# A change to a kernel

A Trainium2 kernel in raw Bass. Each change is traced through the code before it is run; then its result is given, and at the end why.

## The inputs

From the reference program:

~~~python
D_MODEL = 1024
BATCH = 1
SEQ = 512
DEPTH = 2
N_MIXERS = 2
N_GLA = (DEPTH + 1) // 2
N_POOL = DEPTH // 2
EPS = 1e-6
D_FF = 2816
GLA_HEADS = 4
GLA_KD = D_MODEL // 2
GLA_VD = D_MODEL
GLA_DK = GLA_KD // GLA_HEADS
GLA_DV = GLA_VD // GLA_HEADS
GATE_RANK = 16
GATE_TAU = 16.0
CHUNK = 64
POOL_WINDOWS = (2, 4, 8, 16)
POOL_GROUPS = len(POOL_WINDOWS)
POOL_GC = D_MODEL // POOL_GROUPS
MEM_LEN = 256
X_HEADS = 4
X_DH = D_MODEL // X_HEADS
kernel_name = "hybrid_gla_pool_macaron_memxattn"
_drawn_inputs = setup_inputs
def setup_inputs(seed: int = 0) -> dict:
    key = jax.random.key(seed)
    ks = iter(jax.random.split(key, 40))
    def nrm(shape, fan_in):
        return jax.random.normal(next(ks), shape, jnp.float32) * (fan_in ** -0.5)
    def gain(shape):
        return 1.0 + 0.02 * jax.random.normal(next(ks), shape, jnp.float32)
    def small(shape):
        return 0.01 * jax.random.normal(next(ks), shape, jnp.float32)
    D = D_MODEL
    return {
        "x": jax.random.normal(next(ks), (BATCH, SEQ, D), jnp.float32),
        "mem": jax.random.normal(next(ks), (BATCH, MEM_LEN, D), jnp.float32),
        "n_ffn1": gain((DEPTH, D)),
        "ffn1_w_gu": nrm((DEPTH, D, 2 * D_FF), D),
        "ffn1_w_down": nrm((DEPTH, D_FF, D), D_FF),
        "n_mix": gain((DEPTH, D)),
        "gla_w_in": nrm((N_GLA, D, 2 * GLA_KD + 2 * GLA_VD), D),
        "gla_w_g1": nrm((N_GLA, D, GATE_RANK), D),
        "gla_w_g2": nrm((N_GLA, GATE_RANK, GLA_KD), GATE_RANK),
        "gla_b_g": small((N_GLA, GLA_KD)),
        "gla_onorm": gain((N_GLA, GLA_DV)),
        "gla_w_out": nrm((N_GLA, GLA_VD, D), GLA_VD),
        "pool_w": nrm((N_POOL, POOL_GROUPS, POOL_GC, POOL_GC), POOL_GC),
        "pool_b": small((N_POOL, POOL_GROUPS, POOL_GC)),
        "pool_scale": gain((N_POOL, D)),
        "n_xattn": gain((DEPTH, D)),
        "n_mem": gain((DEPTH, D)),
        "x_w_q": nrm((DEPTH, D, D), D),
        "x_w_kv": nrm((DEPTH, D, 2 * D), D),
        "x_w_o": nrm((DEPTH, D, D), D),
        "n_ffn2": gain((DEPTH, D)),
        "ffn2_w_gu": nrm((DEPTH, D, 2 * D_FF), D),
        "ffn2_w_down": nrm((DEPTH, D_FF, D), D_FF),
        "n_final": gain((D,)),
    }
def setup_inputs(seed=0):
    import zlib
    import numpy as np
    out = dict(_drawn_inputs(seed))
    spreads = {}
    factors = {'n_ffn1': 4.032,
     'gla_b_g': 8.0,
     'gla_onorm': 5.109,
     'pool_b': 8.0,
     'pool_scale': 19.359,
     'n_xattn': 8.0,
     'n_mem': 8.0,
     'n_ffn2': 6.351,
     'n_final': 8.442}
    for name, (base, spread) in spreads.items():
        noise = np.random.default_rng([zlib.crc32(name.encode()), seed]).standard_normal(out[name].shape)
        drawn = base * np.exp(spread * noise) if base else spread * noise
        out[name] = __import__('jax').numpy.asarray(drawn.astype(out[name].dtype))
    for name, factor in factors.items():
        out[name] = (out[name] * factor).astype(out[name].dtype)
    return out
~~~

## The kernel

This version passes the check below. Parts that the changes do not touch are left out, as marked.

~~~python
from collections import namedtuple
from contextlib import ExitStack
import concourse.bass as bass
from concourse import mybir
F32 = mybir.dt.float32
F32R = mybir.dt.float32r
I32 = mybir.dt.int32
ALU = mybir.AluOpType
ACT = mybir.ActivationFunctionType
AX_X = mybir.AxisListType.X
P = 128
KB = 1024
def trunk(nc, io, out):
    _, SEQ, D = io.x.shape
    MEM = io.mem.shape[1]
    D_FF = io.ffn1_w_down.shape[1]
    T = SEQ // P
# ... lines 18 to 26 left out
    MT = MEM // P
# ... lines 28 to 33 left out
    at, slot_end, slot_rows = {}, [], []
# ... lines 35 to 37 left out
        at[name] = Place(len(slot_end), placed["parts"], placed["outs"])
# ... lines 39 to 46 left out
        for pair in range(C // 2):
            for g, (_, rows) in enumerate(GROUPS):
                place(("down", n, pair, g), 2, 2 if g == len(GROUPS) - 1 else 0, rows)
    def place_cross_keys(i):
        for pair in range(4):
# ... lines 52 to 59 stand in the diff
    def place_cross(i):
        for kind, *which in CROSS_ORDER[i]:
            if kind == "xv":
                place_value(i, *which)
            else:
                place((kind, i, *which), 2, 2, 0 if kind == "pv" else C)
        for pair in range(4):
# ... lines 67 to 80 left out
        for pair in range(4):
# ... lines 82 to 87 left out
        for pair in range(2):
# ... lines 89 to 101 left out
    LAST = 8
    H_BASE = {0: 0, 1: 8, 2: 16, 3: 24, 4: 32, 6: 40, 7: 48}
    ctx = ExitStack()
    with ctx:
# ... lines 106 to 110 left out
        with ExitStack() as early:
            early.enter_context(nc.sbuf_tensor("below_mem_tok", [P, C // 2, SEQ], F32))
            mem_tok = early.enter_context(nc.sbuf_tensor("mem_tok", [P, MT, D], F32))
            early.enter_context(nc.sbuf_tensor("below_mem_blocks", [P, C // 2, SEQ], F32))
            mem_blocks = early.enter_context(nc.sbuf_tensor("mem_blocks", [P, MT, D], F32))
        h_hi, h_lo = sb("h_hi", [P, C, SEQ], F32R), sb("h_lo", [P, C, SEQ], F32R)
# ... lines 117 to 122 stand in the diff
        rms_tok = sb("rms_tok", [P, T])
        acc = sb("acc", [P, SEQ])
# ... lines 125 to 153 left out
        def region(name, offset, shape, dt=F32):
            with ExitStack() as e:
                if offset:
                    e.enter_context(nc.sbuf_tensor(f"below_{name}", [P, offset // 4], F32))
                return e.enter_context(nc.sbuf_tensor(name, shape, dt))
# ... lines 159 to 181 left out
        qk_hi, qk_lo = region("qk_hi", 68 * KB, [P, 2, SEQ], F32R), region("qk_lo", 72 * KB, [P, 2, SEQ], F32R)
        qin_hi, qin_lo = region("qin_hi", 80 * KB, [P, SEQ], F32R), region("qin_lo", 82 * KB, [P, SEQ], F32R)
# ... lines 184 to 189 stand in the diff
        pT_hi, pT_lo = region("pT_hi", 16 * KB, [P, MT, SEQ], F32R), region("pT_lo", 20 * KB, [P, MT, SEQ], F32R)
        xv_hi, xv_lo = region("xv_hi", 40 * KB, [P, MT, D], F32R), region("xv_lo", 48 * KB, [P, MT, D], F32R)
        m_hi, m_lo = region("m_hi", 28 * KB, [P, C, MEM], F32R), region("m_lo", 72 * KB, [P, C, MEM], F32R)
        mem_norm = ((m_hi, m_lo), tuple(h[:, C // 2:, :].rearrange("p a (b n) -> p (a b) n", n=MEM) for h in (h_hi, h_lo)))
        pT_odd_hi = region("pT_odd_hi", 24 * KB, [P, MT, SEQ], F32R)
        pT_odd_lo = region("pT_odd_lo", 36 * KB, [P, MT, SEQ], F32R)
# ... lines 196 to 203 stand in the diff
        sums = region("sums", 8 * KB + 512, [P, 2, 2, PAD + SEQ])
        means = (sums[:, 0], sums[:, 1])
# ... lines 206 to 215 left out
        names = """first_loaded first_cols_done vec_loaded gates_loaded identity_ready consts_ready mask_ready
# ... lines 217 to 223 left out
                kst_hi_ready kst_lo_ready at_zeroed at_ready at_hi_ready at_lo_ready kv_done s_ready s_hi_ready
# ... lines 225 to 227 left out
                sum_inverted p_ready p_transposed pT_hi_ready pT_lo_ready xo_hi_ready
                pads_zeroed counts_ready shift_ready up_ready window_ready mean_ready
                p_hi_ready p_lo_ready
# ... lines 231 to 237 stand in the diff
        first_w_loaded = [sem(f"first_w_loaded{r}") for r in range(5)]
        block = ctx.enter_context(nc.Block())
# ... lines 240 to 242 left out
        def x_final(f, m):
            if f in X_OUT:
                return sig.evacuated, at[X_OUT[f]].out + m + 1
            return sig.x_ready, C * X_COUNTED.index(f) + m + 1
# ... lines 247 to 253 stand in the diff
        HALF = SEQ // 2
        OUT_BANK = (4, 6, *FREE_BANK, *LAST_BANK, 5, 4)
# ... lines 256 to 361 left out
        def _(pool):
# ... lines 363 to 395 left out
            def add_squares(f):
                for m in range(C - 2 if f == LAST else C):
                    pool.wait_ge(sig.sq_ready, C * (f - 1) + m + 1)
                    if m == 0:
# ... lines 400 to 403 left out
                        nc.gpsimd.tensor_copy(acc[:], sq[:, 0, :]).then_inc(sig.sq_added, 1)
                    else:
                        pool.wait_ge(sig.sq_added, C * (f - 1) + m)
# ... lines 407 to 419 stand in the diff
            row = 0
            pool.wait_ge(sig.h_ready, C)
            for vec in rows:
                pool.dma_start(vec_rows[row:row + vec.shape[0], :], vec).then_inc(sig.vec_loaded, 16)
                row += vec.shape[0]
            pool.dma_start(g1[:], io.gla_w_g1[0].rearrange("(k p) r -> p k r", p=P)).then_inc(sig.gates_loaded, 16)
            for part in range(6):
                pool.dma_start(g2[part * RANK:(part + 1) * RANK, :], io.gla_w_g2[0]).then_inc(sig.gates_loaded, 16)
            pool.wait_ge(sig.part_done, at[("down", 0, 0, 0)].part)
# ... lines 429 to 438 stand in the diff
            pool.dma_start(mem_cols[0][:], mem_scratch.rearrange("(c p) t -> p c t", p=P)).then_inc(sig.mem_loaded, 16)
            add_squares(2)
# ... lines 441 to 443 left out
            pool.wait_ge(sig.part_done, at[("gu", 1, 0)].part)
# ... lines 445 to 454 left out
        def _(pe):
# ... lines 456 to 462 left out
            def project(name, right, nrows=C, k0=0, feed=None, n=SEQ, middle=None, new=None, within=None):
                w = at[name].slot
                pe.wait_ge(sig.w_lo_ready, w + 1)
                if feed is not None:
                    banks = [chunk_bank(at[name].out + c) for c in range(2)]
                    for kk in range(nrows):
                        pe.wait_ge(sig.h_ready, H_BASE[feed] + kk + 1)
                        for c in range(2):
                            last = three_products(ps[:, banks[c], :], weights(w % 2, kk, c),
                                                  (right[0][:, kk, :], right[1][:, kk, :]), kk == 0, kk == nrows - 1)
                            if kk == nrows - 1:
                                last.then_inc(sig.part_done, 1)
                    norm(feed)
                    return
                for c in range(2):
# ... lines 478 to 486 left out
                    last.then_inc(sig.part_done, 1)
                    if middle is not None and c == 0:
                        middle()
            def project_wide(name, outs, half, left, tiles):
# ... lines 491 to 493 left out
                for tt in range(tiles):
# ... lines 495 to 501 left out
                    last.then_inc(sig.part_done, 1)
            def project_values(i, pair, half):
                project_wide(("xv", i, pair, half), ("xv", i, pair, 1), half, mem_norm[i], MT)
            def gate_logits(kk):
                if kk != 3:
                    return
# ... lines 508 to 514 stand in the diff
                        .then_inc(sig.z_done, 1)
            def norm(f):
# ... lines 517 to 519 left out
                if f in SUM_FEEDS:
                    pe.wait_ge(sig.acc_lo_ready, SUM_FEEDS.index(f) + 1)
# ... lines 522 to 528 left out
            def last_norm(half):
                pe.wait_ge(sig.sq_added, C * LAST - 1)
                pe.wait_ge(sig.half_sq, half + 1)
                for n in range(2):
                    ts = slice((2 * half + n) * P, (2 * half + n + 1) * P)
                    to = ps[:, (5, 7)[half], n:n + 1]
# ... lines 535 to 537 left out
            def last_chunk():
                k0, nrows = GROUPS[-1]
                w = at[("down", 3, C // 2 - 1, 2)].slot
                for half in range(2):
                    hs = slice(half * HALF, (half + 1) * HALF)
                    bank = (LAST_BANK[1], 7)[half]
                    if half == 0:
                        pe.wait_ge(sig.half_taken, 1)
# ... lines 546 to 716 left out
            def gla_transpose(h):
# ... lines 718 to 720 left out
                for c in range(2):
# ... lines 722 to 725 left out
                    last.then_inc(sig.part_done, 1)
# ... lines 727 to 729 left out
            def scores(i, h):
                n = HEADS * i + h
                pe.wait_ge(sig.evacuated, at[("xq", i, h)].out + 2)
                if h >= 2:
                    pe.wait_ge(sig.exp_done, T * (n - 1))
                else:
                    pe.wait_ge(sig.tok_ready, TOK_FEEDS.index(4 * i + 2) + 1)
# ... lines 737 to 744 left out
            def transpose_p(i, h):
                n = HEADS * i + h
                pe.wait_ge(sig.p_ready, n + 1)
                for mt in range(MT):
                    for tt in range(T):
                        last = nc.tensor.transpose(ps[:, 4 + 2 * (h % 2) + mt, tt * P:(tt + 1) * P],
                                                   p_tok[:, h, tt, mt * P:(mt + 1) * P], ident[:])
                last.then_inc(sig.p_transposed, 1)
# ... lines 753 to 759 stand in the diff
                    vs = slice(h * DH + c * P, h * DH + (c + 1) * P)
                    for mt in range(MT):
                        last = three_products(ps[:, bank, :], (xv_hi[:, mt, vs], xv_lo[:, mt, vs]),
                                              (right[0][:, mt, :], right[1][:, mt, :]), mt == 0, mt == MT - 1)
                    last.then_inc(sig.part_done, 1)
            def cross(i):
                hh = (h_hi, h_lo)
                project(("xq", i, 0), hh, feed=4 * i + 2)
                project(("xq", i, 1), hh, middle=lambda: scores(i, 0))
                project(("xq", i, 2), hh, middle=lambda: scores(i, 1))
                if i == 0:
                    project(("xq", 0, 3), hh, middle=lambda: scores(0, 2))
                    project_values(0, 0, 0)
# ... lines 773 to 780 stand in the diff
                else:
                    project(("xq", 1, 3), hh, middle=lambda: scores(1, 2))
# ... lines 783 to 791 left out
            def first_cross_out():
# ... lines 793 to 795 left out
                def accumulate(c, kks):
                    for kk in kks:
                        if kk % 2 == 0:
                            pe.wait_ge(sig.evacuated, at[("pv", 1, kk // 2)].out + 2)
# ... lines 800 to 807 left out
                for c in range(2):
                    accumulate(c, (6, 7)).then_inc(sig.part_done, 1)
# ... lines 810 to 830 left out
            def window_means(m):
# ... lines 832 to 836 left out
                for tt in range(T):
                    hi, lo = xt_hi[:, g, tt, ms], xt_lo[:, g, tt, ms]
                    n = min(BAND, SEQ - tt * P)
                    to = ps[:, bank, tt * P:tt * P + n]
# ... lines 841 to 950 left out
        def _(act):
            def hi_part(out_ap, in_ap, **kw):
                return nc.scalar.activation(out_ap, in_ap, ACT.Copy, **kw)
# ... lines 954 to 958 left out
            def split_next(w):
                if w + 2 < SLOTS:
                    split_hi(w % 2, 16 * ((w + 2) // 2 + 1), slot_end[w], slot_rows[w + 2])
# ... lines 962 to 1050 left out
            def part(name, c):
# ... lines 1052 to 1061 left out
            def decayed_qk(h):
# ... lines 1063 to 1072 left out
                hi_part(qk_hi[:], e[:]).then_inc(sig.qk_hi_ready, 1)
                act.wait_ge(sig.cross_scaled, 2 * h + 2)
                hi_part(cross_hi[:], cross_qk[:]).then_inc(sig.cross_hi_ready, 1)
                act.wait_ge(sig.last_diff, h + 1)
                nc.scalar.activation(e[:, 0, :], e[:, 0, :], ACT.Exp, scale=1.0 / TAU).then_inc(sig.last_exp, 1)
            def scores_split(h):
                act.wait_ge(sig.a_done, h + 1)
                hi_part(kst_hi[:], ps[:, 4, :].rearrange("p (t d) -> p t d", t=T)).then_inc(sig.kst_hi_ready, 1)
                act.wait_ge(sig.at_ready, h + 1)
                hi_part(am_hi[:], acc[:].rearrange("p (t d) -> p t d", t=T)).then_inc(sig.at_hi_ready, 1)
            def entering_q(h):
# ... lines 1084 to 1089 left out
                hi_part(qin_hi[:], e[:, 1, :]).then_inc(sig.qin_hi_ready, 1)
            def states(h):
                for n in range(T - 1):
# ... lines 1093 to 1108 stand in the diff
                    nc.scalar.activation(sq[:].rearrange("p a (b n) -> p (a b) n", n=DV)[:, tt, :],
                                         ps[:, bank, (tt % 2) * DV:(tt % 2 + 1) * DV], ACT.Square,
# ... lines 1111 to 1114 left out
            def value_split(h):
                act.wait_ge(*transposed_taken(h))
                hi_part(o_hi[:, 2 * (h % 2):2 * (h % 2) + 2, :], u[:]).then_inc(sig.o_hi_ready, 1)
            def memory_scale():
# ... lines 1119 to 1123 left out
                act.wait_ge(sig.mem_squared, MT)
                nc.scalar.activation(mem_rms[:], mem_rms[:], ACT.Sqrt, bias=eps[:]).then_inc(sig.mem_root, 1)
                act.wait_ge(sig.mem_rms_ready, 1)
                for mt in range(MT):
                    nc.scalar.activation(mem_tok[:, mt, :], mem_tok[:, mt, :], ACT.Copy,
                                         scale=mem_rms[:, mt:mt + 1]).then_inc(sig.mem_scaled, 1)
            def memory_store():
                columns_of = mem_scratch.rearrange("(b i) t -> i b t", i=32)
                for mt in range(MT):
                    act.wait_ge(sig.blocks_ready, mt + 1)
# ... lines 1134 to 1147 left out
            def cross_keys(i, pairs):
                for pair in pairs:
                    for c in range(2):
                        bank = part(("xk", i, pair), c)
                        hi_part(xk_hi[:, 2 * pair + c, :], ps[:, bank, 0:MEM]).then_inc(sig.xk_hi_ready, 1)
                    split_next(at[("xk", i, pair)].slot)
            def pool_output(m):
                o = at["pool"].out + m
                act.wait_ge(sig.evacuated, o)
                act.wait_ge(sig.part_done, at["pool"].part + m + 1)
                if m >= 2:
                    act.wait_ge(sig.x_ready, C * X_COUNTED.index(6) + m - 1)
                nc.scalar.activation(t[:, m % 2, :], ps[:, o % 4, :], ACT.Identity, bias=pool_shift[:, m:m + 1],
                                     scale=col("pool_scale", m)).then_inc(sig.evacuated, 1)
            def band_split():
                act.wait_ge(sig.band_step, 15)
                hi_part(later_hi[:], band[:, :, 1, :]).then_inc(sig.band_hi_ready, 1)
                hi_part(first_hi[:, :, 0:BAND], band[:, :, 0, :]).then_inc(sig.band_hi_ready, 1)
                hi_part(first_hi[:, :, BAND:], band[:, :, 0, BAND - 1:BAND].broadcast_to([P, 2, SEQ - BAND]))\
                    .then_inc(sig.band_hi_ready, 1)
            def tokens(tt):
                act.wait_ge(sig.xt_transposed, tt + 1)
                act.wait_ge(sig.tok_ready, TOK_FEEDS.index(5) + 1)
                hi_part(xt_hi[:, :, tt, :], ps[:, TOKENS_BANK[tt], :].rearrange("p (g c) -> p g c", g=2),
                        scale=rms_tok[:, tt:tt + 1]).then_inc(sig.xt_hi_ready, 1)
            def window_means(m):
                act.wait_ge(sig.band_done, m // 2 * 2 - 2)
                hi_part(pt_hi[:, m - 4, :], ps[:, BAND_BANK[m - 4], :], scale=gain(5, m)).then_inc(sig.pt_hi_ready, 1)
            def pooled(g):
                act.wait_ge(sig.mean_ready, g + 1)
                hi_part(p_hi[:, 2 * g:2 * g + 2, :], means[g][:, :, PAD:PAD + SEQ]).then_inc(sig.p_hi_ready, 1)
            def softmax(i, h):
                n = HEADS * i + h
                act.wait_ge(sig.neg_max_ready, n + 1)
                for tt in range(T):
                    nc.scalar.activation(p_tok[:, h, tt, :],
# ... lines 1184 to 1198 stand in the diff
            def cross_outputs(i, h):
                for c in range(2):
                    bank = part(("pv", i, h), c)
                    hi_part(xo_hi[:, 2 * h + c, :], ps[:, bank, :]).then_inc(sig.xo_hi_ready, 1)
# ... lines 1203 to 1210 left out
            def cross_query(i, h):
                for c in range(2):
# ... lines 1213 to 1217 left out
                    hi_part(xq_hi[:, 2 * (h % 2) + c, :], ps[:, bank, :]).then_inc(sig.xq_hi_ready, 1)
                if (i, h) != (1, 3):
                    split_next(at[("xq", i, h)].slot)
            def cross(i):
# ... lines 1222 to 1225 left out
                if i == 0:
                    cross_query(0, 3)
                    p_split(0, 0)
# ... lines 1229 to 1248 stand in the diff
                    cross_outputs(1, 0)
                    p_split(1, 2)
                    softmax(1, 3)
                    cross_outputs(1, 1)
                    cross_outputs(1, 2)
                    p_split(1, 3)
                    split_next(at[("xq", 1, 3)].slot)
# ... lines 1256 to 1260 left out
            def gates_split():
                act.wait_ge(sig.gates_loaded, 112)
                hi_part(g1_hi, g1[:].unsqueeze(2).broadcast_to([P, C, 3, RANK])).then_inc(sig.g_hi_ready, 1)
                hi_part(g2_all[:], g2[:]).then_inc(sig.g_hi_ready, 1)
# ... lines 1265 to 1267 left out
            def copy_in(m):
                act.wait_ge(sig.h_ready, m + 1)
                hi_part(x[:, m, :], ps[:, IN_BANK[m], :]).then_inc(sig.x_in_act, 1)
            act.wait_ge(sig.cols_ready, 1)
            for m in range(C):
                if m in FIRST:
# ... lines 1274 to 1276 left out
                    hi_part(w_hi[:, 0, rows_now, :], raw[:, 0, rows_now, :])\
                        .then_inc(sig.first_w_hi if r < PIECES - 1 else sig.w_hi_ready, 1)
                act.wait_ge(sig.part_done, at[("in", m)].part + 1)
                hi_part(h_hi[:, m, :], ps[:, IN_BANK[m], :], scale=gain(0, m)).then_inc(sig.h_hi_ready, 1)
# ... lines 1281 to 1404 left out
        def _(dve):
            def lo_part(out_ap, value, hi):
                return nc.vector.tensor_tensor(out_ap, value, hi.bitcast(F32), ALU.subtract)
# ... lines 1408 to 1413 left out
            def split_next(w):
                if w + 2 < SLOTS:
                    split_lo(w % 2, w + 3, slot_rows[w + 2])
            def part(name, c):
# ... lines 1418 to 1528 left out
            def last_squares():
                dve.wait_ge(sig.sq_ready, C * LAST - 1)
                dve.wait_ge(sig.sq_added, C * LAST - 2)
                nc.vector.tensor_tensor(acc[:], acc[:], sq[:, 0, :], ALU.add).then_inc(sig.sq_added, 1)
            def take_half():
                dve.wait_ge(sig.half_done, 2)
                dve.wait_ge(sig.half_x, 2)
                half_residual(7, slice(0, HALF), slice(HALF, SEQ), sig.half_taken)
                dve.wait_ge(sig.half_taken, 2)
            def last_scaled(half):
                hs = slice(half * HALF, (half + 1) * HALF)
                dve.wait_ge(sig.half_sq, half + 1)
                nc.vector.tensor_scalar_mul(x[:, C - 1, hs], x[:, C - 1, hs], gain(LAST, C - 1)).then_inc(sig.y_ready, 1)
            def last_inverse(half):
                dve.wait_ge(sig.tok_root, len(TOK_FEEDS) + half)
                nc.vector.reciprocal(rms_tok[:, 2 * half:2 * half + 2], rms_tok[:, 2 * half:2 * half + 2])\
                  .then_inc(sig.tok_ready, 1)
                dve.wait_ge(sig.tok_ready, len(TOK_FEEDS) + half)
            def plain_residual(name, f, m):
                bank = part(name, m % 2)
                nc.vector.tensor_tensor(x[:, m, :], ps[:, bank, :], x[:, m, :], ALU.add).then_inc(sig.evacuated, 1)
                if f is not None:
                    feed(f, m)
            def gates_negative(pair):
                hs = slice(2 * pair, 2 * pair + 2)
                dve.wait_ge(sig.z_biased, 2 * pair + 2)
                nc.vector.scalar_tensor_tensor((u, gate[1])[pair][:], b[:, hs, :], -1.0, b[:, hs, :],
                                               ALU.mult, ALU.min)\
                  .then_inc(sig.gate_neg, 1)
            def gates_sum(pair):
                hs, ln = slice(2 * pair, 2 * pair + 2), (u, gate[1])[pair]
                dve.wait_ge(sig.gate_ln, pair + 1)
                nc.vector.scalar_tensor_tensor(ln[:], b[:, hs, :], 0.0, ln[:], ALU.min, ALU.subtract)\
                  .then_inc(sig.gate_log, 1)
# ... lines 1563 to 1569 stand in the diff
                return ap.rearrange("p (n c) -> p n c", c=chunk)
            def decayed_qk(h, meanwhile=None):
# ... lines 1572 to 1584 left out
                nc.vector.tensor_tensor(e[:, 0, :], q[:, h % 2, :], e[:, 0, :], ALU.mult).then_inc(sig.qk_scaled, 1)
                nc.vector.tensor_tensor(e[:, 1, :], k[:, h % 2, :], e[:, 1, :], ALU.mult).then_inc(sig.qk_scaled, 1)
                dve.wait_ge(sig.cross_exp, 2 * h + 2)
                for half, factor in ((0, k), (1, q)):
                    nc.vector.tensor_tensor(halves(cross_qk[:])[:, :, half, :], halves(factor[:, h % 2, :])[:, :, half, :],
                                            halves(cross_qk[:])[:, :, half, :], ALU.mult).then_inc(sig.cross_scaled, 1)
                dve.wait_ge(sig.qk_hi_ready, h + 1)
                dve.wait_ge(sig.qk_scaled, 2 * h + 2)
                lo_part(qk_lo[:], e[:], qk_hi[:]).then_inc(sig.qk_lo_ready, 1)
# ... lines 1594 to 1598 left out
                lo_part(cross_lo[:], cross_qk[:], cross_hi[:]).then_inc(sig.cross_lo_ready, 1)
                dve.wait_ge(sig.last_exp, h + 1)
                nc.vector.tensor_tensor(k[:, h % 2, :], k[:, h % 2, :], e[:, 0, :], ALU.mult).then_inc(sig.kst_ready, 1)
            def scores_split(h):
                dve.wait_ge(sig.kst_hi_ready, h + 1)
                lo_part(kst_lo[:], ps[:, 4, :].rearrange("p (t d) -> p t d", t=T), kst_hi[:])\
# ... lines 1605 to 1611 stand in the diff
                    dve.wait_ge(sig.at_lo_ready, h)
                nc.vector.copy_predicated(masked, mask[:].bitcast(I32).unsqueeze(1).broadcast_to([P, T, P]),
                                          ps[:, 5, :].rearrange("p (t d) -> p t d", t=T)).then_inc(sig.at_ready, 1)
                dve.wait_ge(sig.at_hi_ready, h + 1)
                lo_part(am_lo[:], masked, am_hi[:]).then_inc(sig.at_lo_ready, 1)
            def entering_q(h):
                dve.wait_ge(sig.in_exp, h + 1)
                nc.vector.tensor_tensor(e[:, 1, :], q[:, h % 2, :], e[:, 1, :], ALU.mult).then_inc(sig.qin_ready, 1)
                dve.wait_ge(sig.qin_hi_ready, h + 1)
                lo_part(qin_lo[:], e[:, 1, :], qin_hi[:]).then_inc(sig.qin_lo_ready, 1)
            def states(h):
                dve.wait_ge(sig.decay_ready, h + 1)
                for n in range(T - 1):
# ... lines 1625 to 1630 left out
                    else:
                        dve.wait_ge(sig.s_ready, 3 * h + n)
                        nc.vector.scalar_tensor_tensor(S[:, n % 2, :], S[:, (n - 1) % 2, :], decay[:, n:n + 1], update,
                                                       ALU.mult, ALU.add).then_inc(sig.s_ready, 1)
                    dve.wait_ge(sig.s_hi_ready, 3 * h + n + 1)
# ... lines 1636 to 1641 stand in the diff
                    scaled_lo_part(v_lo[:, :, tt, :], ps[:, bank, :].rearrange("p (h d) -> p h d", h=2),
                                   rms_tok[:, tt:tt + 1], v_hi[:, :, tt, :]).then_inc(sig.evacuated, 1)
# ... lines 1644 to 1664 left out
            def gated(h):
                dve.wait_ge(sig.part_done, at[f"t{h}"].part + 2)
                for c in range(2):
                    bank = 6 + c if h == 1 else part(f"t{h}", c)
                    dve.wait_ge(sig.r_silu, 2 * h + c + 1)
                    nc.vector.scalar_tensor_tensor(u[:, c, :], ps[:, bank, :], col("gla_onorm", c),
                                                   gate[h % 2][:, c, :],
                                                   ALU.mult, ALU.mult).then_inc(transposed_taken(h)[0], 1)
# ... lines 1673 to 1699 left out
            def evacuate_split(name, c, n, hi_sem, hi_count, lo, hi):
                bank = part(name, c)
                dve.wait_ge(hi_sem, hi_count)
                lo_part(lo, ps[:, bank, 0:n], hi).then_inc(sig.evacuated, 1)
# ... lines 1704 to 1726 left out
                last.then_inc(sig.p_ready, 1)
            def turn_blocks(i, h):
# ... lines 1729 to 1735 stand in the diff
                n = HEADS * i + h
                if (i, h) in BY_BLOCKS:
# ... lines 1738 to 1744 stand in the diff
                               xv_lo[:, mt, vs], xv_hi[:, mt, vs])
            def cross_outputs(i, h):
                for c in range(2):
                    evacuate_split(("pv", i, h), c, SEQ, sig.xo_hi_ready, C * i + 2 * h + c + 1, xo_lo[:, 2 * h + c, :],
                                   xo_hi[:, 2 * h + c, :])
# ... lines 1750 to 1772 left out
            def cross(i):
# ... lines 1774 to 1777 left out
                if i == 0:
                    cross_query(0, 3)
                    p_split(0, 0)
                    p_split(0, 1)
# ... lines 1782 to 1797 stand in the diff
                else:
                    p_split(1, 0)
                    cross_query(1, 3)
                    p_split(1, 1)
                    cross_outputs(1, 0)
# ... lines 1803 to 1814 left out
            def windows(g):
# ... lines 1816 to 1823 left out
                for n, step in enumerate(steps):
# ... lines 1825 to 1827 left out
                    nc.vector.tensor_tensor(dst[:, :, PAD:], src[:, :, PAD:], src[:, :, PAD - step:PAD + SEQ - step],
                                            ALU.add).then_inc(sig.window_ready, 1)
# ... lines 1830 to 1880 left out
            for m in range(C):
                if m in FIRST:
# ... lines 1883 to 1888 left out
                    lo_part(w_lo[:, 0, rows_now, :], raw[:, 0, rows_now, :], w_hi[:, 0, rows_now, :])\
                        .then_inc(sig.first_w_lo if r < PIECES - 1 else sig.w_lo_ready, 1)
                dve.wait_ge(sig.h_hi_ready, m + 1)
                scaled_lo_part(h_lo[:, m, :], ps[:, IN_BANK[m], :], gain(0, m), h_hi[:, m, :]).then_inc(sig.h_ready, 1)
                if m % 2 == 1 and m < C - 1:
                    nc.vector.tensor_copy(x[:, m - 1, :], ps[:, IN_BANK[m - 1], :]).then_inc(sig.x_in_dve, 1)
            dve.wait_ge(sig.first_w_hi, PIECES)
            lo_part(w_lo[:, 1, 0:C // 2, :], raw[:, 1, 0:C // 2, :], w_hi[:, 1, 0:C // 2, :])\
                .then_inc(sig.first_w_lo, 1)
            dve.wait_ge(sig.w_hi_ready, 2)
            lo_part(w_lo[:, 1, C // 2:, :], raw[:, 1, C // 2:, :], w_hi[:, 1, C // 2:, :]).then_inc(sig.w_lo_ready, 1)
            nc.vector.tensor_copy(x[:, C - 2, :], ps[:, IN_BANK[C - 2], :]).then_inc(sig.x_in_dve, 1)
            dve.wait_ge(sig.x_in_act, 4)
            dve.wait_ge(sig.x_in_dve, 4)
# ... lines 1903 to 1906 left out
            nc.vector.tensor_tensor(gt[:], ps[0:3 * GR, 6, :], rms[0:3 * GR, :], ALU.mult).then_inc(sig.gt_ready, 1)
            dve.wait_ge(sig.gt_ready, 1)
            dve.wait_ge(sig.gt_hi_ready, 1)
            lo_part(gt_all[GR:2 * GR, :], gt[GR:2 * GR, :], gt_all[GR:2 * GR, :]).then_inc(sig.gt_lo_ready, 1)
# ... lines 1911 to 1917 left out
            query_key("K0", k, 1.0, between=gates_biased, split=False)
            split_next(at["K0"].slot)
# ... lines 1920 to 1929 stand in the diff
            decayed_qk(1, lambda: output_gate(0, split=False))
            split_next(at["R0"].slot)
# ... lines 1932 to 2069 left out
~~~

## The check

Each version is built for the chip and then run in the instruction-level simulator with its race detector on. The run must end, and the outputs must be finite and agree with the reference within bounds. A version can fail by a data race, a semaphore race, a deadlock, NaN or inf, wrong values, a read of memory that it has not written, or a refusal by the build. The simulator fills memory that was never written with NaN and refuses most reads of bytes that still belong to an earlier tile.

## Change 1, to the kernel above

~~~diff
--- before.py
+++ after.py
@@ -52,8 +52,8 @@
             place(("xk", i, pair), 2, 2, C)
             if (i, pair) == (0, 1):
                 place("t3", 2, 2)
-    CROSS_ORDER = ((("xq", 0), ("xq", 1), ("xq", 2), ("xq", 3), ("xv", 0, 0), ("xv", 0, 1), ("xv", 1, 0), ("pv", 0),
-                    ("xv", 1, 1), ("pv", 1), ("pv", 2), ("pv", 3)),
+    CROSS_ORDER = ((("xq", 0), ("xq", 1), ("xq", 2), ("xq", 3), ("xv", 0, 0), ("xv", 0, 1), ("xv", 1, 0), ("xv", 1, 1),
+                    ("pv", 0), ("pv", 1), ("pv", 2), ("pv", 3)),
                    (("xq", 0), ("xq", 1), ("xq", 2), ("xq", 3), ("pv", 0), ("pv", 1), ("pv", 2), ("pv", 3)))
     def place_value(i, pair, half):
         place(("xv", i, pair, half), MT, MT * half, C)
@@ -117,6 +117,7 @@
         mem_scratch = nc.dram_tensor("mem_scratch", [D, MEM], F32).ap()
         BY_BLOCKS = ((0, 0), (0, 1), (0, 2), (0, 3), (1, 0), (1, 1))
         p_scratch = nc.dram_tensor("p_scratch", [len(BY_BLOCKS), T, MEM, P], F32).ap()
+        rms_scratch = nc.dram_tensor("rms_scratch", [T, P], F32).ap()
         raw = sb("raw", [P, 2, C, COLS])
         w_hi, w_lo = sb("w_hi", [P, 2, C, COLS], F32R), sb("w_lo", [P, 2, C, COLS], F32R)
         rms = sb("rms", [P, SEQ])
@@ -184,6 +185,7 @@
         kst_hi, kst_lo = region("kst_hi", 76 * KB, [P, T, DK], F32R), region("kst_lo", 78 * KB, [P, T, DK], F32R)
         am_hi, am_lo = region("am_hi", 84 * KB, [P, T, P], F32R), region("am_lo", 86 * KB, [P, T, P], F32R)
         e = region("e", 88 * KB, [P, 2, SEQ])
+        scan_mask = region("scan_mask", 66 * KB, [P, SEQ])
         gate = (t, region("gate_odd", 92 * KB, [P, 2, SEQ]))
         mem_cols = (region("mem_cols0", 20 * KB, [P, C, MEM]), region("mem_cols1", 88 * KB, [P, C, MEM]))
         p_tok = region("p_tok", 0, [P, HEADS, T, MEM])
@@ -196,8 +198,17 @@
         xk_hi, xk_lo = region("xk_hi", 56 * KB, [P, C, MEM], F32R), region("xk_lo", 64 * KB, [P, C, MEM], F32R)
         xq_hi, xq_lo = region("xq_hi", 80 * KB, [P, 4, SEQ], F32R), region("xq_lo", 88 * KB, [P, 4, SEQ], F32R)
         xo_hi, xo_lo = region("xo_hi", 56 * KB, [P, C, SEQ], F32R), region("xo_lo", 80 * KB, [P, C, SEQ], F32R)
-        probs_T = ((pT_hi, pT_lo), (pT_odd_hi, pT_odd_lo))
+        probs_T = ((pT_hi, pT_lo), (pT_odd_hi, pT_odd_lo), (h_hi[:, 0:2, :], h_lo[:, 0:2, :]),
+                   (h_hi[:, 2:4, :], h_lo[:, 2:4, :]))
+        STORED_BY_ACT = ((0, 3), (1, 1))
+        def p_all_stored(n):
+            by_act = sum(which in STORED_BY_ACT for which in BY_BLOCKS[:n + 1])
+            if BY_BLOCKS[n] in STORED_BY_ACT:
+                return sig.p_stored_by_act, 64 * by_act
+            return sig.p_stored, 64 * (n + 1 - by_act)
         p_blocks = sq[:].rearrange("p a n -> p (a n)")
+        def p_columns(n):
+            return p_scratch[n].rearrange("t (b i) s -> i (t b) s", i=32)
         def p_raw(h):
             return p_tok[:, h, :, :].rearrange("p t m -> p (t m)").rearrange("p (a s) -> p a s", a=MT)
         up = region("up", 0, [P, 4, PAD + SEQ])
@@ -231,7 +242,7 @@
                 y_ready y_transposed y_out_by_dve y_out_by_act stored
                 tok_inverse tok_ready
                 band_step band_hi_ready band_lo_ready xt_transposed xt_hi_ready xt_lo_ready
-                band_done pt_hi_ready pt_lo_ready half_taken half_done half_x half_sq p_blocks_ready p_stored p_loaded first_w_hi first_w_lo x_in_act x_in_dve tok_squared t1_taken"""
+                band_done pt_hi_ready pt_lo_ready half_taken half_done half_x half_sq rms_stored tok_loaded p_stored_by_act p_blocks_ready p_stored p_loaded first_w_hi first_w_lo x_in_act x_in_dve tok_squared t1_taken"""
         sig = namedtuple("Semaphores", names)(*[sem(name) for name in names.split()])
         raw_loaded = [sem("raw_loaded_even"), sem("raw_loaded_odd")]
         x_loaded = [sem(f"x_loaded{r}") for r in range(6)]
@@ -247,7 +258,7 @@
         RMS_FEEDS = (0, 1, 3, 4, 5, 7)
         SUM_FEEDS = (1, 3, 4, 7)
         SPREAD_FEEDS = (0, 5)
-        TOK_FEEDS = (0, 1, 2, 5, 6, LAST)
+        TOK_FEEDS = (0, 2, 5, 6, LAST)
         OUT_PIECES = ((0, 0), (1, 0), (0, 1), (1, 1), (2, 0), (3, 0), (2, 1), (3, 1))
         LAST_BANK = tuple((at[("down", 3, C // 2 - 1, 2)].out + c) % 4 for c in range(2))
         FREE_BANK = tuple((bank + 2) % 4 for bank in LAST_BANK)
@@ -407,13 +418,13 @@
                         nc.gpsimd.tensor_tensor(acc[:], acc[:], sq[:, m % 2, :], ALU.add).then_inc(sig.sq_added, 1)
             def turn_p(i, h):
                 n = BY_BLOCKS.index((i, h))
-                pool.wait_ge(sig.p_blocks_ready, n + 1)
-                to = p_scratch[n].rearrange("t (b i) s -> i (t b) s", i=32)
-                for a in range(4):
-                    pool.dma_start(to[:, :, 32 * a:32 * (a + 1)],
-                                   p_blocks[32 * a:32 * (a + 1), :].rearrange("i (b j) -> i b j", j=32))\
-                        .then_inc(sig.p_stored, 16)
-                pool.wait_ge(sig.p_stored, 64 * (n + 1))
+                if (i, h) not in STORED_BY_ACT:
+                    pool.wait_ge(sig.p_blocks_ready, n + 1)
+                    for a in range(4):
+                        pool.dma_start(p_columns(n)[:, :, 32 * a:32 * (a + 1)],
+                                       p_blocks[32 * a:32 * (a + 1), :].rearrange("i (b j) -> i b j", j=32))\
+                            .then_inc(sig.p_stored, 16)
+                pool.wait_ge(*p_all_stored(n))
                 for mt in range(MT):
                     pool.dma_start(p_raw(h)[:, mt, :].rearrange("p (t s) -> p t s", t=T),
                                    p_scratch[n].rearrange("t (a p) s -> a p t s", a=MT)[mt]).then_inc(sig.p_loaded, 16)
@@ -429,10 +440,16 @@
             pool.dma_start(mem_tok[:], io.mem[0].rearrange("(t p) d -> p t d", p=P)).then_inc(sig.mem_loaded, 16)
             add_squares(1)
             pool.wait_ge(sig.norm_summed, 1)
-            nc.gpsimd.memset(acc[:], 1.0).then_inc(sig.scanmask_ready, 1)
+            nc.gpsimd.memset(scan_mask[:], 1.0).then_inc(sig.scanmask_ready, 1)
             pool.wait_ge(sig.scanmask_ready, 1)
-            nc.gpsimd.memset(acc[:].rearrange("p (n c) -> p n c", c=P)[:, :, 0:1], 0.0)\
+            nc.gpsimd.memset(scan_mask[:].rearrange("p (n c) -> p n c", c=P)[:, :, 0:1], 0.0)\
               .then_inc(sig.scanmask_ready, 1)
+            nc.gpsimd.memset(acc[:], 0.0).then_inc(sig.at_zeroed, 1)
+            pool.wait_ge(sig.norm_ready, RMS_FEEDS.index(1) + 1)
+            pool.dma_start(rms_scratch.rearrange("t p -> (t p)").unsqueeze(0), rms[0:1, :]).then_inc(sig.rms_stored, 16)
+            pool.wait_ge(sig.rms_stored, 16)
+            pool.dma_start(rms_tok[:], rms_scratch.rearrange("t p -> p t"), allow_slow_non_contiguous=True)\
+                .then_inc(sig.tok_loaded, 16)
             pool.wait_ge(sig.mem_stored, MT * 4 * 16)
             pool.wait_ge(sig.qin_ready, HEADS)
             pool.wait_ge(sig.decay_ready, HEADS)
@@ -508,7 +525,6 @@
                 pe.wait_ge(sig.g_lo_ready, 2)
                 pe.wait_ge(sig.gt_lo_ready, 1)
                 pe.wait_ge(sig.norm_ready, 2)
-                pe.wait_ge(sig.tok_ready, TOK_FEEDS.index(1) + 1)
                 for h in range(HEADS):
                     hs = slice(h * DK, (h + 1) * DK)
                     nc.tensor.matmul(ps[:, 4 + h, :], g2_all[:, hs], gt_all[:], start=True, stop=True)\
@@ -753,7 +769,7 @@
             def weighted_values(i, h):
                 n = HEADS * i + h
                 pe.wait_ge(sig.pT_lo_ready, n + 1)
-                right = probs_T[h % 2]
+                right = probs_T[h]
                 pe.wait_ge(sig.evacuated, at[("xv", i, h // 2, 1)].out + MT)
                 for c in range(2):
                     bank = chunk_bank(at[("pv", i, h)].out + c)
@@ -773,8 +789,8 @@
                     scores(0, 3)
                     project_values(0, 0, 1)
                     project_values(0, 1, 0)
+                    project_values(0, 1, 1)
                     weighted_values(0, 0)
-                    project_values(0, 1, 1)
                     weighted_values(0, 1)
                     weighted_values(0, 2)
                     weighted_values(0, 3)
@@ -1093,16 +1109,20 @@
                     act.wait_ge(sig.s_ready, 3 * h + n + 1)
                     hi_part(S_hi[:, n, :], S[:, n % 2, :]).then_inc(sig.s_hi_ready, 1)
             def values(pair):
+                act.wait_ge(sig.tok_loaded, 16)
                 for tt in range(T):
                     bank = part(("V", pair, 1), tt)
                     hi_part(v_hi[:, :, tt, :], ps[:, bank, :].rearrange("p (h d) -> p h d", h=2),
                             scale=rms_tok[:, tt:tt + 1]).then_inc(sig.v_hi_ready, 1)
             def output_gate(h):
+                if h < 3:
+                    split_next(at[f"R{h}"].slot)
                 for c in range(2):
                     act.wait_ge(sig.evacuated, at[f"R{h}"].out + c + 1)
                     nc.scalar.activation(gate[h % 2][:, c, :], gate[h % 2][:, c, :], ACT.Silu)\
                       .then_inc(sig.r_silu, 1)
-                split_next(at[f"R{h}"].slot)
+                if h == 3:
+                    split_next(at["R3"].slot)
             def outputs(h):
                 for tt in range(T):
                     bank = part(f"c{h}", tt // 2)
@@ -1184,15 +1204,22 @@
                                          ps[:, 4 + 2 * (h % 2) + tt // 2, (tt % 2) * MEM:(tt % 2 + 1) * MEM],
                                          ACT.Exp, bias=sbias[:, tt:tt + 1], scale=rms_tok[:, tt:tt + 1],
                                          accum_out=ssum[:, tt:tt + 1]).then_inc(sig.exp_done, 1)
+            def store_p(i, h):
+                n = BY_BLOCKS.index((i, h))
+                act.wait_ge(sig.p_blocks_ready, n + 1)
+                for a in range(4):
+                    act.dma_start(p_columns(n)[:, :, 32 * a:32 * (a + 1)],
+                                  p_blocks[32 * a:32 * (a + 1), :].rearrange("i (b j) -> i b j", j=32))\
+                       .then_inc(sig.p_stored_by_act, 16)
             def p_split(i, h):
                 if (i, h) in BY_BLOCKS:
                     act.wait_ge(sig.p_loaded, 32 * (BY_BLOCKS.index((i, h)) + 1))
                 else:
                     act.wait_ge(sig.p_transposed, h - 1)
                 if h >= 2:
-                    act.wait_ge(sig.part_done, at[("pv", i, h - 2)].part + 2)
+                    act.wait_ge(sig.part_done, at[("xq", i, 3)].part + 2)
                 raw_p = p_raw(h) if (i, h) in BY_BLOCKS else ps[:, 4 + 2 * (h % 2):6 + 2 * (h % 2), :]
-                hi_part(probs_T[h % 2][0][:], raw_p).then_inc(sig.pT_hi_ready, 1)
+                hi_part(probs_T[h][0][:], raw_p).then_inc(sig.pT_hi_ready, 1)
             def cross_values(i, pair, mt):
                 bank = part(("xv", i, pair, 1), mt)
                 hi_part(xv_hi[:, mt, pair * 2 * DH:(pair + 1) * 2 * DH], ps[:, bank, :]).then_inc(sig.xv_hi_ready, 1)
@@ -1229,20 +1256,22 @@
                     p_split(0, 1)
                     split_next(at[("xv", 0, 0, 0)].slot)
                     softmax(0, 3)
+                    split_next(at[("xv", 0, 0, 1)].slot)
                     cross_values(0, 0, 0)
                     cross_values(0, 0, 1)
-                    split_next(at[("xv", 0, 0, 1)].slot)
+                    store_p(0, 3)
                     split_next(at[("xv", 0, 1, 0)].slot)
-                    cross_outputs(0, 0)
                     p_split(0, 2)
                     cross_values(0, 1, 0)
                     cross_values(0, 1, 1)
+                    cross_outputs(0, 0)
+                    p_split(0, 3)
                     cross_outputs(0, 1)
-                    p_split(0, 3)
                     cross_outputs(0, 2)
                     split_next(at[("xv", 0, 1, 1)].slot)
                     cross_outputs(0, 3)
                 else:
+                    store_p(1, 1)
                     p_split(1, 0)
                     cross_query(1, 3)
                     p_split(1, 1)
@@ -1563,7 +1592,7 @@
                 dve.wait_ge(sig.gate_log, pair + 1)
                 dve.wait_ge(sig.scanmask_ready, 2)
                 for c in range(2):
-                    nc.vector.tensor_tensor_scan(b[:, 2 * pair + c, :], acc[:], ln[:, c, :], 0.0, ALU.mult, ALU.add)\
+                    nc.vector.tensor_tensor_scan(b[:, 2 * pair + c, :], scan_mask[:], ln[:, c, :], 0.0, ALU.mult, ALU.add)\
                       .then_inc(sig.b_ready, 1)
                 dve.wait_ge(sig.b_ready, 2 * pair + 2)
             def by_chunk(ap, chunk):
@@ -1605,7 +1634,6 @@
                     .then_inc(sig.kst_lo_ready, 1)
                 masked = acc[:].rearrange("p (t d) -> p t d", t=T)
                 if h == 0:
-                    nc.vector.memset(acc[:], 0.0).then_inc(sig.at_zeroed, 1)
                     dve.wait_ge(sig.at_zeroed, 1)
                     dve.wait_ge(sig.mask_ready, 1)
                 else:
@@ -1636,6 +1664,7 @@
                     dve.wait_ge(sig.s_ready, 3 * h + n + 1)
                     lo_part(S_lo[:, n, :], S[:, n % 2, :], S_hi[:, n, :]).then_inc(sig.s_lo_ready, 1)
             def values(pair, tiles):
+                dve.wait_ge(sig.tok_loaded, 16)
                 for tt in tiles:
                     bank = part(("V", pair, 1), tt)
                     dve.wait_ge(sig.v_hi_ready, T * pair + tt + 1)
@@ -1729,7 +1758,7 @@
                 n = BY_BLOCKS.index((i, h))
                 dve.wait_ge(sig.p_ready, HEADS * i + h + 1)
                 if n > 0:
-                    dve.wait_ge(sig.p_stored, 64 * n)
+                    dve.wait_ge(*p_all_stored(n - 1))
                 nc.vector.transpose(p_blocks, p_tok[:, h, :, :].rearrange("p t m -> p (t m)"))\
                     .then_inc(sig.p_blocks_ready, 1)
             def p_split(i, h):
@@ -1738,7 +1767,7 @@
                     dve.wait_ge(sig.p_loaded, 32 * (BY_BLOCKS.index((i, h)) + 1))
                 dve.wait_ge(sig.pT_hi_ready, n + 1)
                 raw_p = p_raw(h) if (i, h) in BY_BLOCKS else ps[:, 4 + 2 * (h % 2):6 + 2 * (h % 2), :]
-                lo_part(probs_T[h % 2][1][:], raw_p, probs_T[h % 2][0][:]).then_inc(sig.pT_lo_ready, 1)
+                lo_part(probs_T[h][1][:], raw_p, probs_T[h][0][:]).then_inc(sig.pT_lo_ready, 1)
             def cross_values(i, pair, mt):
                 vs = slice(pair * 2 * DH, (pair + 1) * 2 * DH)
                 evacuate_split(("xv", i, pair, 1), mt, 2 * COLS, sig.xv_hi_ready, MT * (2 * i + pair) + mt + 1,
@@ -1782,16 +1811,16 @@
                     split_next(at[("xv", 0, 0, 0)].slot)
                     softmax(0, 3)
                     turn_blocks(0, 3)
+                    split_next(at[("xv", 0, 0, 1)].slot)
                     cross_values(0, 0, 0)
                     cross_values(0, 0, 1)
-                    split_next(at[("xv", 0, 0, 1)].slot)
                     split_next(at[("xv", 0, 1, 0)].slot)
-                    cross_outputs(0, 0)
                     p_split(0, 2)
                     cross_values(0, 1, 0)
                     cross_values(0, 1, 1)
+                    cross_outputs(0, 0)
+                    p_split(0, 3)
                     cross_outputs(0, 1)
-                    p_split(0, 3)
                     cross_outputs(0, 2)
                     split_next(at[("xv", 0, 1, 1)].slot)
                     cross_outputs(0, 3)
@@ -1920,10 +1949,9 @@
             gates_sum(0)
             decayed_qk(0)
             split_next(at["V", 0, 0].slot)
-            values(0, (0, 1))
+            values(0, range(T))
+            scores_split(0)
             gates_sum(1)
-            values(0, (2, 3))
-            scores_split(0)
             split_next(at["V", 0, 1].slot)
             entering_q(0)
             states(0)
~~~

### Trace

1. Hunks, in order.
 - `CROSS_ORDER[0]` moves `("xv",1,1)` before `("pv",0)`, which renumbers outs.
 - A new DRAM tensor `rms_scratch [4,128]`.
 - `scan_mask` at 66 KB, 2 KB per partition.
 - `probs_T` grows to four entries, two of them slices of `h_hi`/`h_lo`. `STORED_BY_ACT`, `p_all_stored` and `p_columns` are added.
 - New semaphores `rms_stored`, `tok_loaded` and `p_stored_by_act`.
 - `TOK_FEEDS` loses feed 1.
 - Pool: `turn_p`, scan mask, zeroing of `acc`, and a round trip of `rms` into `rms_tok`.
 - PE: one wait removed; `probs_T[h]`; the order of `project_values(0,1,1)`.
 - ACT: `values` wait, earlier `split_next` in `output_gate`, `store_p`, `p_split`, cross order.
 - DVE: scan operand, removed memset, `values` wait, `turn_blocks`, `p_split`, cross order, GLA start order.

2. Do the out numbers still match the evacuation order? Let xv(0,0,1) own outs o, o+1. Then xv(0,1,1) owns o+2, o+3, pv0 owns o+4, o+5, and pv1 o+6, o+7. PE issues `project_values(0, 1, 1)` and then `weighted_values(0, 0)`. DVE runs cross_values(0,0,*), cross_values(0,1,*), cross_outputs(0,0), (0,1), (0,2), (0,3), and ACT matches. pv0 reuses the banks of o, o+1, which cross_values(0,0) frees. The total of outs is unchanged, so later bank constants, computed from `at`, keep their values.

3. Can the weight slots deadlock? With xv(0,1,1) at slot s, `split_next(at[("xv", 0, 0, 1)].slot)` supplies s. On both ACT and DVE it runs before cross_values(0,0,*), and it needs only slot s-2 consumed by `project_values(0,0,1)`. That follows `scores(0,3)`, which waits for `exp_done` 4*2 = 8, given by softmax(0,1). No cycle.

4. May `h_hi[:, 0:2]` and `[:, 2:4]` be overwritten by the probabilities? Readers of the normalised h in cross are xq 0 to 3. ACT waits `part_done, at[("xq", i, 3)].part + 2` for h >= 2, and the Trainium skill states that matmuls complete in program order, so all four have finished. DVE writes `h_lo` only after `pT_hi_ready`. `mem_norm[1]` uses `h[:, C // 2:, :]`, chunks 4 to 7, hence disjoint. `mem_tok` starts after 8 KB below it, also chunks 4 to 7 of the same space. The next feed writes h after an output projection that sums all eight xo chunks, so after pv 3. Shapes: `p_raw(h)` is [128,2,512] and the slice is [128,2,512]. F32R is written by ACT through `Copy`, as before. Closed.

5. Was the removed wait on pv(i,h-2) needed? It guarded two alternating buffers; now h = 0..3 each have their own. For i = 1, h = 0, pv(0,0) finished long before xq(1,0) could start, through x. Closed.

6. Counts for `p_all_stored`: n = 0,1,2 give p_stored 64, 128, 192; n = 3 gives by_act 64; n = 4 gives p_stored 64*(5-1) = 256; n = 5 gives by_act 128. Pool stores n = 0,1,2,4, four DMAs of 16 each: 256 in all. ACT stores n = 3 and 5: 128. Every wait asks for the full total issued so far. Could the n = 5 store meet the wait for 64? DVE transposes n = 5 only after p_stored 256, which pool issues after its own wait for 64. Ordered.

7. Does pool still order its load into `p_raw(h)` after DVE's transpose read? It drops `p_blocks_ready` for n = 3 and 5, but ACT waited for it before the DMAs whose completion pool awaits. DVE's next write of `p_blocks` waits `p_all_stored(n - 1)`. Closed by that chain.

8. Where does ACT sit in `store_p`? For (0,3) it follows softmax(0,3) and cross_values(0,0,*); DVE runs `turn_blocks(0, 3)` before its cross_values(0,0,*), needing `p_ready` 4 and p_stored 192. For (1,1), DVE's printed branch starts `p_split(1, 0)`, `cross_query(1, 3)`, `p_split(1, 1)`, with no transpose between. Since p_split(1,1) needs that transpose, it lies before the branch, and ACT's wait for `p_blocks_ready` 6 can end. ACT DMAs are HWDGE with a plain copy, legal, and the full 64 or 128 is awaited as the skill's semaphore rule demands.

9. Is `rms_tok` right? `norm_ready` RMS_FEEDS.index(1)+1 = 2 is the inverse rms of feed 1. One row of 512 goes to DRAM, `rms_stored` 16 is awaited, then "t p -> p t" gives [128,4]: token tt*128+p lands at [p,tt]. ACT and DVE `values` both wait `tok_loaded` 16, the total. The earlier feed-0 use of rms_tok precedes feed 1; the feed-2 rewrite follows the GLA output. The body of `norm` for a feed outside `TOK_FEEDS` is left out.

10. The `TOK_FEEDS` counts: `scores` waits index(2)+1 = 2 and index(6)+1 = 4; `tokens` waits 3; `last_inverse` waits len = 5 and 6 where LAST is the fifth. All are derived, and the one printed `index(1)` is removed.

11. `scan_mask` occupies 66 to 68 KB, ending where `qk_hi` starts. Pool writes it after `add_squares(1)`, which needs all eight x chunks, so the feed-forward block's down products have been read. `xk_lo` at 64 to 72 KB comes after the GLA scans. Other regions near 66 KB are left out. The scan reads it after `scanmask_ready` 2, so no unwritten bytes.

12. `acc` is zeroed by pool after the same `norm_summed` wait that used to precede the mask memset; DVE's first `copy_predicated` still waits `at_zeroed` 1. The scans no longer touch `acc`, so no WAR remains.

13. GLA order: DVE runs `scores_split(0)` before `gates_sum(1)`. The first wait is `kst_hi_ready`, which ACT raises after `a_done` from PE's scores of head 0. Head 0 uses b of pair 0; pair 1 is needed by heads 2 and 3. ACT's and PE's sequences here are left out, but nothing printed makes head 0 depend on pair 1.

14. `output_gate` on ACT: `split_next(R h)` waits for R's parts, which the later `evacuated` wait already implied. No new cycle, and w_hi order is unchanged.

15. No printed line yields a fault. The riskiest new access is the write of probabilities into `h_hi[:, 0:4]`, closed by the wait on xq(i,3) part + 2 and by the chunk split with `mem_norm[1]`. The remaining doubt is 66 KB and the hidden order around `gates_sum(1)`. The forecast is a pass.

Verdict before the run: it passes the check (chance of passing: 77 in 100).

### Result

The version failed with a semaphore race.

~~~text
SemaphoreRace: Pool (I-633) increments semaphore 233:p_loaded from 96 to 112 and is not ordered after Activation (I-7216)'s wait for it >= 96, which can be met by Pool (I-630) (incremented it to 80), Pool (I-631) (incremented it to 96) and also by Pool (I-631) (incremented it to 96) and this update: on hardware the wait may pass after either.
~~~

## Trying a fix

Activation's wait for `p_loaded` 96 is `p_split(0, 2)`, 32 * 3. I-630 and I-631 are Pool's two loads for n = 2. I-633, taking 96 to 112, is the first load for n = 3. The message says I-633 can help meet the 96 while a load for n = 2 is unfinished.

Before, Pool's own stores for n = 3 lay between those loads, likely behind them in its queue, and Pool awaited them. With `if (i, h) not in STORED_BY_ACT:` Activation stores n = 3, so `p_stored_by_act` 64 says nothing of Pool's earlier loads. The same gap stands before n = 5.

Pool must see `p_loaded` 32 * n before loading an Activation-stored n. Waiting in `turn_p` covers both, and Activation's and DVE's waits.

~~~diff
--- before.py
+++ after.py
@@ -425,4 +425,6 @@
                                        p_blocks[32 * a:32 * (a + 1), :].rearrange("i (b j) -> i b j", j=32))\
                             .then_inc(sig.p_stored, 16)
+                else:
+                    pool.wait_ge(sig.p_loaded, 32 * n)
                 pool.wait_ge(*p_all_stored(n))
                 for mt in range(MT):
~~~

For n = 3 Pool waits for 96 and for n = 5 for 160, each the full total of loads already issued, so the next increment follows every increment counted by the consumers' waits. No cycle arises: those loads need nothing later to complete. No memory or count changes. For n = 4 Pool's own stores still intervene. The remaining risk is a second fault hidden by the first, such as the rewritten cross order or the probabilities in `h_hi`. Chance of passing: 83 in 100.

The patched version passed the check.

The check confirms that the added wait closes the race; the patched version was not run on a chip. It cures the fault, at the price that blocks 3 and 5 no longer start loading while the block before them may still load. The wait before block 5 was not tested alone. "Pool must see `p_loaded` 32 * n" is too strong: a semaphore of their own for those loads would serve too. "says nothing of Pool's earlier loads" is too broad: ACT issues `store_p(0, 3)` after the wait for `p_loaded` 64 in `p_split(0, 1)`, so only block 2's load is left unproved.

## Why change 1 failed

The Trainium skill's DMA page has all 16 engines post an SWDGE increment, each after that engine's earlier writes. In the passing kernel, Pool's awaited stores of block 3 therefore proved block 2's load complete. The page also warns that, with two DMAs in flight on one semaphore, a wait for the earlier one's count can pass before its data has all landed. A chip could thus let ACT split an unloaded part of `p_raw(2)`; how often was not measured.

The trace in hindsight. Step 6 recounted only the store semaphores, and its "Every wait asks for the full total issued so far" was never tried on `p_loaded`. Step 8 came nearest: it asked whether ACT's wait for `p_blocks_ready` 6 can end, not which DMAs could supply the count for `p_split(0, 2)`. Step 7 noted the dropped `p_blocks_ready` wait but not that the stores and the `p_stored` wait behind block 2's load went with it.

The printed code showed it: in `turn_p`, block 3 goes straight to `pool.wait_ge(*p_all_stored(n))`, now on ACT's stores, then to more increments of `p_loaded`. ACT issues `store_p(0, 3)` before it reaches `p_split(0, 2)`, so that later wait holds nothing back. Blocks 4 and 5 have the same shape through `(1, 1)`.

Step 15's "No printed line yields a fault" was therefore false. Its doubts about 66 KB and `gates_sum(1)` were no part of the failure; the patched version leaves those lines unchanged.

To carry over. When DMAs and their completion wait move from one queue to another engine, check which earlier DMAs on the old queue that wait also proved complete. Then recount any semaphore those earlier DMAs share with later ones.
